# A change to a kernel

A Trainium2 kernel in Tile for eight cores. Each change is traced through the code before it is run; then its result is given, and at the end why.

## The inputs

From the reference program:

~~~python
D_MODEL = 2048
BATCH = 1
SEQ = 512
DEPTH = 2
N_MIXERS = 2
N_FOX = (DEPTH + 1) // 2
N_RWKV = DEPTH // 2
FOX_HEAD_DIM = 64
FOX_HEADS = D_MODEL // FOX_HEAD_DIM
Q_BLOCK = 128
RWKV_HEAD_DIM = 64
RWKV_HEADS = D_MODEL // RWKV_HEAD_DIM
DECAY_LORA = max(32, int(round(1.8 * math.sqrt(D_MODEL) / 32)) * 32)
ICLR_LORA = max(32, int(round(1.8 * math.sqrt(D_MODEL) / 32)) * 32)
VRES_LORA = max(32, int(round(1.3 * math.sqrt(D_MODEL) / 32)) * 32)
N_SHIFT_MIX = 6
NORM_EPS = 1e-6
LNX_EPS = 64e-5
kernel_name = "fox_rwkv7_interleaved_adaln_trunk"
_drawn_inputs = setup_float32
def setup_float32(seed: int = 0) -> dict:
    key = jax.random.key(0)
    ks = iter(jax.random.split(key, 40))
    D, H = D_MODEL, FOX_HEADS
    def nrm(shape, scale):
        return jax.random.normal(next(ks), shape, jnp.float32) * scale
    def uni(shape, lo, hi):
        return jax.random.uniform(next(ks), shape, jnp.float32, minval=lo, maxval=hi)
    return {
        "x": nrm((BATCH, SEQ, D), 1.0),
        "c": nrm((BATCH, D), 1.0),
        "norm_w": 1.0 + nrm((DEPTH, D), 0.02),
        "w_mod": nrm((DEPTH, D, 3 * D), D ** -0.5),
        "b_mod": nrm((DEPTH, 3 * D), 0.02),
        "fox_w_in": nrm((N_FOX, D, 4 * D + H), D ** -0.5),
        "fox_b_f": uni((N_FOX, H), 1.0, 4.0),
        "fox_q_norm_w": 1.0 + nrm((N_FOX, FOX_HEAD_DIM), 0.02),
        "fox_k_norm_w": 1.0 + nrm((N_FOX, FOX_HEAD_DIM), 0.02),
        "fox_w_out": nrm((N_FOX, D, D), D ** -0.5),
        "rwkv_mu": uni((N_RWKV, N_SHIFT_MIX, D), 0.0, 1.0),
        "rwkv_w_in": nrm((N_RWKV, 4, D, D), D ** -0.5),
        "rwkv_w0": uni((N_RWKV, D), -6.0, -1.0),
        "rwkv_w1": nrm((N_RWKV, D, DECAY_LORA), D ** -0.5),
        "rwkv_w2": nrm((N_RWKV, DECAY_LORA, D), 0.5 * DECAY_LORA ** -0.5),
        "rwkv_a0": nrm((N_RWKV, D), 0.1),
        "rwkv_a1": nrm((N_RWKV, D, ICLR_LORA), D ** -0.5),
        "rwkv_a2": nrm((N_RWKV, ICLR_LORA, D), 0.5 * ICLR_LORA ** -0.5),
        "rwkv_v0": nrm((N_RWKV, D), 0.1),
        "rwkv_v1": nrm((N_RWKV, D, VRES_LORA), D ** -0.5),
        "rwkv_v2": nrm((N_RWKV, VRES_LORA, D), 0.5 * VRES_LORA ** -0.5),
        "rwkv_k_k": 0.85 + nrm((N_RWKV, D), 0.02),
        "rwkv_k_a": 1.0 + nrm((N_RWKV, D), 0.02),
        "rwkv_r_k": nrm((N_RWKV, RWKV_HEADS, RWKV_HEAD_DIM), 0.1),
        "rwkv_lnx_w": 1.0 + nrm((N_RWKV, D), 0.02),
        "rwkv_lnx_b": nrm((N_RWKV, D), 0.02),
        "rwkv_w_out": nrm((N_RWKV, D, D), D ** -0.5),
    }
def setup_float32(seed=0):
    import zlib
    import numpy as np
    out = dict(_drawn_inputs(seed))
    spreads = {}
    factors = {'norm_w': 3.114,
     'fox_q_norm_w': 8.0,
     'fox_k_norm_w': 8.0,
     'rwkv_a0': 3.169,
     'rwkv_v0': 2.924,
     'rwkv_lnx_w': 40.631,
     'rwkv_lnx_b': 39.123,
     'rwkv_k_k': 4.902,
     'rwkv_k_a': 2.676}
    for name, (base, spread) in spreads.items():
        noise = np.random.default_rng([zlib.crc32(name.encode()), seed]).standard_normal(out[name].shape)
        drawn = base * np.exp(spread * noise) if base else spread * noise
        out[name] = __import__('jax').numpy.asarray(drawn.astype(out[name].dtype))
    for name, factor in factors.items():
        out[name] = (out[name] * factor).astype(out[name].dtype)
    return out
def setup_inputs():
    return {k: jnp.asarray(v).astype(jnp.bfloat16) for k, v in setup_float32(0).items()}
~~~

## The kernel

This version passes the check below. Parts that the changes do not touch are left out, as marked.

~~~python
import math
import numpy as np
import ml_dtypes
from concourse import mybir
import concourse.bass as bass
BF = mybir.dt.bfloat16
F32 = mybir.dt.float32
F16 = mybir.dt.float16
ALU = mybir.AluOpType
ACT = mybir.ActivationFunctionType
AX = mybir.AxisListType
RG = [list(range(8))]
C8 = ("core_a", "core_b", "hbm")
LNEXP = "natural_log_exp_and_others"
# ... lines 15 to 58 left out
    return np.concatenate(cols, axis=1).astype(ml_dtypes.bfloat16), off
def kernel(tc, ins, outs):
    nc = tc.nc
    V, A, G, T = nc.vector, nc.scalar, nc.gpsimd, nc.tensor
    tab_np, off = _const_table()
    NT = tab_np.shape[1]
    tab = nc.inline_tensor(tab_np, name="const_tab")
    out = outs[0][0]
    def exchange(dst, src, pattern, kind):
        with tc.collective(replica_groups=RG, shared_outs=[dst], sems=1) as cc:
            (r,) = cc.sems
            inc = cc.remote_dma_broadcast_einops(dst, src, remote_sem=r, **{kind: pattern})
            cc.wait_inc(r, inc, acquire=[dst])
    from contextlib import ExitStack
    with tc.sbuf_pool(name="k", bufs=1) as kp, tc.sbuf_pool(name="w", bufs=1) as wp, \
            tc.sbuf_pool(name="fox", bufs=2) as fx, tc.psum_pool(name="ps", bufs=1) as pp:
        es = ExitStack()
        ea = es.enter_context(tc.sbuf_pool(name="early", bufs=2, reuse_waits="tile"))
        def big(shape, dt=BF):
            return fx.tile(shape, dt, name="bigt", tag="A", bufs=6)
        def ps(X, shape=(128, 512), dt=F32, tag="w"):
# ... lines 80 to 120 stand in the diff
        V.memset(lxe[:], 64e-5)
        lnb = kp.tile([128, 1], F32, name="lnb")
        V.memset(lnb[:], 0.5 * math.log(2.0 ** 20))
        col = kp.tile([128, 76], F32, name="col")
        def cols(src, n, a):
            p = ps("B", (128, n), BF)
            T.transpose(p[:], src[:], idb[0:n, 0:n])
# ... lines 128 to 139 stand in the diff
            for k in range(16):
                T.matmul(pm[:, b:b + 1], lhsT=wm0[k // 8][:, k % 8, b * 128:(b + 1) * 128], rhs=cact[:, k:k + 1], start=(k == 0), stop=(k == 15))
        mod0 = kp.tile([128, 4], F32, name="mod0")
        V.tensor_tensor(out=mod0[:], in0=pm[:], in1=col[:, 32:36], op=ALU.add)
        mall = kp.tile([128, 8, 4], F32, name="mall")
        exchange(mall[:], mod0[:], "R p f -> S p R f", "repeat")
        g0 = kp.tile([128, 8, 2], F32, name="g0")
        V.scalar_tensor_tensor(out=g0[:], in0=mall[:, :, 2:4], scalar=1.0, in1=col[:, 16:32].rearrange("p (r b) -> p r b", b=2), op0=ALU.add, op1=ALU.mult)
        V.tensor_copy(out=xs[1][0:1, 0, 0:1], in_=mod0[0:1, 0:1])
        V.tensor_copy(out=xs[1][0:1, 1, 0:1], in_=mod0[0:1, 0:1])
        for t in range(2):
            ld(out=xs[1][:, t, :], in_=xsrc(2 + t))
        fwv = ins["fox_w_in"][0].rearrange("(k p) n -> p k n", p=128)
        fw = []
        for j in range(2):
            fw.append(big([128, 16, 256]))
# ... lines 156 to 161 stand in the diff
        ld(out=wf[:], in_=fwv[:, :, bass.ds(pid * 4 + 8192, 4)])
        bft = kp.tile([1, 4], BF, name="bft")
        ld(out=bft[:], in_=ins["fox_b_f"][0:1, :])
        for j in range(2, 4):
            fw.append(big([128, 16, 256]))
            ld(out=fw[j][:], in_=fwv[:, :, bass.ds(pid * 256 + j * 2048, 256)])
        for i, (l, m) in enumerate(((0, 2), (1, 0), (1, 1), (1, 2))):
            ld(out=rr[2 * i:2 * i + 2, :], in_=ch(ins["b_mod"][l][bass.ds(pid * 256 + m * 2048, 256)]))
        ld(out=rr[8:10, :], in_=ch(ins["norm_w"][1][bass.ds(pid * 256, 256)]))
        for i, n in enumerate(("rwkv_w0", "rwkv_a0", "rwkv_v0", "rwkv_k_k", "rwkv_k_a", "rwkv_r_k", "rwkv_lnx_w", "rwkv_lnx_b")):
# ... lines 172 to 178 stand in the diff
            ld(out=d[:], in_=wmv[l][:, :, bass.ds(pid * 256 + m * 2048, 256)])
            wmr.append(d)
        xo = ea.tile([128, 4, 256], BF, name="xo", bufs=1)
        ld(out=xo[:], in_=ins["x"][0].rearrange("(t p) d -> p t d", p=128)[:, :, bass.ds(pid * 256, 256)])
        wout0 = fx.tile([128, 16, 256], BF, name="wout0", bufs=1)
        ld(out=wout0[:], in_=ins["fox_w_out"][0].rearrange("(k p) n -> p k n", p=128))
        l1w = wp.tile([128, 2, 256], BF, name="l1w")
        for n, o, w in (("rwkv_w1", 0, 96), ("rwkv_a1", 96, 96), ("rwkv_v1", 192, 64)):
            ld(out=l1w[:, :, o:o + w], in_=ins[n][0].rearrange("(k p) n -> p k n", p=128))
        l2w = wp.tile([96, 3, 256], BF, name="l2w")
# ... lines 189 to 200 stand in the diff
            A.activation(out=dst, in_=t1[:], func=ACT.Exp, scale=-0.5)
        hT = ea.tile([128, 16, 512], F16, name="hT", bufs=1)
        junk = ea.tile([128, 1024], BF, name="junk", bufs=1)
        junk2 = ea.tile([128, 1024], BF, name="junk2", bufs=1)
        for hf in range(2):
            ssq = kp.tile([128, 2, 2], F32, name="ssq%d" % hf)
            dg = ea.tile([128, 2, 128], F16, name="dg")
# ... lines 208 to 216 left out
            for k2 in range(8):
                pt = ps("AB"[k2 % 2], (128, 2, 256))
# ... lines 219 to 230 left out
        def proj(X, lhs, rhs, m=128, tag="w"):
            p = ps(X, tag=tag)
            for k in range(16):
                T.matmul(p[0:m, :], lhsT=lhs(k), rhs=rhs(k), start=(k == 0), stop=(k == 15))
            return p
        qk = {}
        for j, nm in ((0, "q"), (1, "k")):
            dst = fx.tile([128, 2, 512], F16, name="qk" + nm, bufs=1)
# ... lines 239 to 241 left out
            for b in range(2):
# ... lines 243 to 245 left out
                pn = ps("B")
                T.matmul(pn[:], lhsT=cb("blk"), rhs=sq[:], start=True, stop=True)
                ln = ea.tile([128, 512], F32, name="ln")
# ... lines 249 to 257 left out
        pb = ps("B", (128, 1))
# ... lines 259 to 264 left out
        V.tensor_copy(out=bf_c[0:68, :], in_=pb[0:68, :])
        fab = ea.tile([68, 512], F32, name="fab", bufs=1)
        fmn = ea.tile([68, 512], F32, name="fmn", bufs=1)
        A.activation(out=fab[:], in_=pf[0:68, :], func=ACT.Abs, bias=bf_c[0:68, :])
        A.activation(out=fab[:], in_=fab[:], func=ACT.Exp, scale=-1.0)
        A.activation(out=fab[:], in_=fab[:], func=ACT.Ln, bias=1.0)
        V.tensor_scalar(out=fmn[:], in0=pf[0:68, :], scalar1=bf_c[0:68, :], scalar2=0.0, op0=ALU.add, op1=ALU.min)
        cum = ea.tile([68, 512], F32, name="cum", bufs=1)
        V.tensor_tensor_scan(out=cum[:], data0=fmn[:], data1=fab[:], initial=0.0, op0=ALU.add, op1=ALU.subtract)
        chi = ea.tile([68, 512], BF, name="chi", bufs=1)
        cmd = ea.tile([68, 512], BF, name="cmd", bufs=1)
        cr = fx.tile([68, 512], BF, name="cr", bufs=1)
        V.tensor_scalar(out=chi[:], in0=cum[:], scalar1=-1.0, scalar2=None, op0=ALU.mult)
        V.scalar_tensor_tensor(out=fmn[:], in0=cum[:], scalar=-1.0, in1=chi[:], op0=ALU.mult, op1=ALU.subtract)
        V.tensor_copy(out=cmd[:], in_=fmn[:])
        V.tensor_copy(out=cr[0:32, :], in_=chi[0:32, :])
        V.tensor_copy(out=cr[32:64, :], in_=cmd[32:64, :])
        V.tensor_tensor(out=cr[64:68, :], in0=fmn[64:68, :], in1=cmd[64:68, :], op=ALU.subtract)
        vT = kp.tile([128, 2, 512], BF, name="vT")
        vtok = fx.tile([128, 4, 256], BF, name="vtok", bufs=1)
        for b in range(2):
            p = proj("A", lambda k: fw[2][:, k, b * 128:(b + 1) * 128], lambda k: hT[:, k, :])
            A.activation(out=vT[:, b, :], in_=p[:], func=ACT.Copy)
            pt = ps("B", (128, 4, 128), BF)
# ... lines 289 to 370 stand in the diff
        HP = [slice(0, 64), slice(64, 128)]
        hlast = kp.tile([128, 2, 2], F16, name="hlast")
        V.memset(hlast[:], 0.0)
        S = kp.tile([128, 2, 64], F32, name="S")
        V.memset(S[:], 0.0)
        Sb0 = kp.tile([128, 2, 64], BF, name="Sb0")
        V.memset(Sb0[:], 0.0)
        state = {"Sb": Sb0}
        def f32t():
# ... lines 380 to 402 stand in the diff
            for t in range(2):
                for c in range(2):
                    T.matmul(pss[:, t:t + 1], lhsT=sqx[:, c, t * 128:(t + 1) * 128], rhs=ones[:, 0:1], start=(c == 0), stop=(c == 1))
            st1 = kp.tile([128, 2], F32, name="st1%d" % hf)
            V.tensor_copy(out=st1[:], in_=pss[:])
            sta = kp.tile([128, 8, 2], F32, name="sta%d" % hf)
            exchange(sta[:], st1[:], "R p f -> S p R f", "repeat")
# ... lines 410 to 418 stand in the diff
            for t in range(2):
                T.matmul(pr1[:, t * 128:(t + 1) * 128], lhsT=r1[:, t:t + 1].broadcast_to([128, 128]), rhs=idf[:], start=True, stop=True)
            hq = wk.tile([128, 2, 258], F16, name="hq", bufs=1)
            V.tensor_copy(out=hq[:, :, 0:2], in_=hlast[:])
            for c in range(2):
                V.tensor_tensor(out=gx[:, c, :], in0=gx[:, c, :], in1=pr1[:], op=ALU.mult)
                V.tensor_scalar(out=hq[:, c, 2:258], in0=gx[:, c, :], scalar1=modr[:, 2 + c:3 + c], scalar2=None, op0=ALU.add)
# ... lines 426 to 429 left out
            def mixof(i):
                m = wk.tile([128, 2, 256], F16, name="mix", bufs=3)
                for c in range(2):
                    V.tensor_scalar(out=m[:, c, :], in0=xx[:, c, :], scalar1=col[:, 46 + 2 * i + c:47 + 2 * i + c], scalar2=None, op0=ALU.mult)
                V.tensor_tensor(out=m[:], in0=m[:], in1=hq[:, :, 2:258], op=ALU.add)
                return m
            def gather(i, m):
                g = big([128, 8, 2, 256], F16)
                exchange(g[:], m[:], "R p b t -> S p R b t", "repeat")
                d[i] = g
# ... lines 440 to 443 left out
            def lora1(m, idx, o, w):
# ... lines 445 to 449 left out
                A.activation(out=lpart[0:w, idx, :], in_=p[0:w, :], func=ACT.Copy)
            gather(2, mixof(2))
            lora1(mixof(1), 0, 0, 96)
            lora1(mixof(4), 1, 96, 96)
            mv = mixof(3)
# ... lines 455 to 478 stand in the diff
                return p
            def lora2(idx, w):
                p = ps(X, (128, 2, 256))
                for b in range(2):
                    T.matmul(p[:, b, :], lhsT=l2w[0:w, idx, b * 128:(b + 1) * 128], rhs=d["hall"][0:w, :, idx, :], start=True, stop=True, skip_group_check=True)
                return p
            def blk(rhs):
                p = ps(X, (128, 2, 256))
                T.matmul(p[:].rearrange("p b t -> p (b t)"), lhsT=cb("blk"), rhs=rhs[:].rearrange("p b t -> p (b t)"), start=True, stop=True)
                return p
# ... lines 489 to 510 stand in the diff
            V.tensor_tensor(out=D[:, :, :, 0:64], in0=cs, in1=ref.broadcast_to([128, 2, 4, 64]), op=ALU.subtract)
            V.tensor_tensor(out=D[:, :, :, 64:65], in0=cum_[:, :, 1:257].rearrange("p b (c t) -> p b c t", t=64)[:, :, :, 63:64], in1=ref, op=ALU.subtract)
            A.activation(out=Ep[:], in_=D[:], func=ACT.Exp, scale=c1)
            A.activation(out=En[:], in_=D[:, :, :, 1:65], func=ACT.Exp, scale=-c1)
            fd = wk.tile([128, 2, 5], F32, name="fd", bufs=1)
            V.tensor_tensor(out=fd[:, :, 0:3], in0=cs[:, :, 1:4, 32], in1=cs[:, :, 0:3, 32], op=ALU.subtract)
# ... lines 517 to 523 stand in the diff
            for b in range(2):
                A.activation(out=kkr[:, b, :], in_=pk[:, b, :], func=ACT.Copy, scale=col[:, 64 + b:65 + b])
                A.activation(out=sq[:, b, :], in_=pk[:, b, :], func=ACT.Square, scale=col[:, 64 + b:65 + b])
                V.tensor_scalar(out=kf[:, b, :], in0=tha[:, b, :], scalar1=ka[:, b:b + 1], scalar2=ka[:, 2 + b:3 + b], op0=ALU.mult, op1=ALU.add)
            V.tensor_tensor(out=kpr[:], in0=pk[:], in1=kf[:], op=ALU.mult)
# ... lines 529 to 543 stand in the diff
                return wk.tile([128, 8, 64], dt, name=nm, bufs=bufs)
            def prod(lhs, rhs):
                p = ps(X, (128, 8, 64))
                for j in range(8):
                    for P in HP:
                        T.matmul(p[P, j, :], lhsT=lhs(P, j), rhs=rhs(P, j), start=True, stop=True, skip_group_check=True)
                return p
            def fm(t):
                return lambda P, j: t[P, j // 4, (j % 4) * 64:(j % 4) * 64 + 64]
# ... lines 553 to 558 stand in the diff
            p = prod(fm(Am), fm(Bm))
            V.tensor_tensor(out=Lm[:], in0=p[:], in1=mb("ls"), op=ALU.mult)
            Lo = {l: wk.tile([128, 8, 64], BF, name="Lo", bufs=3) for l in (2, 4, 8, 16, 32)}
            V.tensor_tensor(out=Lo[2][:], in0=Lm[:], in1=mb("lv2"), op=ALU.mult)
            V.tensor_tensor(out=X_[:], in0=Lm[:], in1=mb("lv1"), op=ALU.mult)
# ... lines 564 to 569 stand in the diff
                A.activation(out=PT[:], in_=p[:], func=ACT.Copy)
                py_ = prod(cm(X_), cm(PT))
                px_ = prod(cm(PT), cm(X_)) if l < 32 else None
# ... lines 573 to 584 stand in the diff
            V.tensor_tensor(out=ce(BF_[:]), in0=ce(Bm[:]), in1=fb, op=ALU.mult)
            V.tensor_tensor(out=ce(KF_[:]), in0=ce(Km[:]), in1=fb, op=ALU.mult)
            for src, dst in ((BF_, Bk), (KF_, Kk), (vv, Vk)):
                p = prod(fm(src), lambda P, j: idq[P, :])
# ... lines 589 to 595 stand in the diff
                V.scalar_tensor_tensor(out=rk[:, b, :], in0=prr[:, b, :], scalar=col[:, 68 + b:69 + b], in1=kpr[:, b, :], op0=ALU.mult, op1=ALU.mult)
            p = blk(rk)
            V.tensor_tensor(out=bon[:], in0=p[:], in1=vv[:], op=ALU.mult)
            p = prod(fm(Bm), fm(Rm))
# ... lines 600 to 605 stand in the diff
                for b in range(2):
                    V.tensor_scalar(out=Sn[:, b, :], in0=S[:, b, :], scalar1=Ft[:, b, 4:5], scalar2=None, op0=ALU.mult)
                    V.tensor_scalar(out=S[:, b, :], in0=S[:, b, :], scalar1=Ft[:, b, 4:5], scalar2=None, op0=ALU.mult)
                Sb = Sn
            py = ps(X, (128, 2, 256), tag="y")
            for c in range(4):
# ... lines 612 to 625 left out
                if not (hf == 1 and c == 3):
# ... lines 627 to 631 left out
                    Sn = wk.tile([128, 2, 64], BF, name="Sb")
                    for b in range(2):
                        V.scalar_tensor_tensor(out=Sn[:, b, :], in0=S[:, b, :], scalar=Ft[:, b, c:c + 1], in1=pd[:, b, :], op0=ALU.mult, op1=ALU.add)
                    for b in range(2):
                        V.scalar_tensor_tensor(out=S[:, b, :], in0=S[:, b, :], scalar=Ft[:, b, c:c + 1], in1=pd[:, b, :], op0=ALU.mult, op1=ALU.add)
                for b in range(2):
                    o = slice(c * 64, (c + 1) * 64)
                    for P in HP:
                        T.matmul(py[P, b, o], lhsT=Sb[P, b, :], rhs=Rm[P, b, o], start=True, stop=False, skip_group_check=True)
# ... lines 641 to 654 stand in the diff
            T.matmul(pc[:].rearrange("p b t -> p (b t)"), lhsT=cb("cen"), rhs=yb[:].rearrange("p b t -> p (b t)"), start=True, stop=True)
            sq = b16t()
            A.activation(out=sq[:], in_=pc[:], func=ACT.Square)
            pvv = blk(sq)
            ln = f32t()
            A.activation(out=ln[:], in_=pvv[:], func=ACT.Ln, scale=1.0 / 64, bias=lxe[:])
            A.activation(out=ln[:], in_=ln[:], func=ACT.Exp, scale=-0.5)
            yg = t2("yg", bufs=1)
            for b in range(2):
                V.scalar_tensor_tensor(out=ln[:, b, :], in0=pc[:, b, :], scalar=col[:, 70 + b:71 + b], in1=ln[:, b, :], op0=ALU.mult, op1=ALU.mult)
                V.scalar_tensor_tensor(out=ln[:, b, :], in0=ln[:, b, :], scalar=col[:, 72 + b:73 + b], in1=bon[:, b, :], op0=ALU.add, op1=ALU.add)
# ... lines 666 to 675 stand in the diff
                    for b in range(2):
# ... lines 677 to 692 stand in the diff
~~~

## The check

Each version is built for the chip and then run in the instruction-level simulator with its race detector on. The run must end, and the outputs must be finite and agree with the reference within bounds. A version can fail by a data race, a semaphore race, a deadlock, NaN or inf, wrong values, a read of memory that it has not written, or a refusal by the build. The simulator fills memory that was never written with NaN and refuses most reads of bytes that still belong to an earlier tile. Tile gives a tile its slot at its first write; tiles of one tag take their slots in the order in which the code first writes them, while other ready work may be reordered; a deadlock over slots is found when the kernel is built.

## Change 1, to the kernel above

~~~diff
--- before.py
+++ after.py
@@ -80,41 +80,37 @@
             return pp.tile(list(shape), dt, name="pst", tag=tag + X, bufs={"w": 3, "y": 1}[tag])
         pid = nc.sync.partition_id()
         ld = nc.sync.dma_start
-        al = nc.scalar.dma_start
         ch = lambda a: a.rearrange("(k p) -> k p", p=128)
         rc = kp.tile([16, 128], BF, name="rc")
         ld(out=rc[:], in_=ch(ins["c"][0]))
         ctab = kp.tile([128, NT], BF, name="ctab")
         cb = lambda n: ctab[:, off[n][0]:off[n][1]]
-        al(out=ctab[:, 0:128], in_=tab[:, 0:128])
+        ld(out=ctab[:, 0:128], in_=tab[:, 0:128])
         rb = kp.tile([20, 128], BF, name="rb")
-        al(out=rb[0:16, :], in_=ch(ins["norm_w"][0]))
+        nc.scalar.preload_act_table_set(LNEXP)
         wmv = [ins["w_mod"][l].rearrange("(k p) n -> p k n", p=128) for l in range(2)]
         wm0 = [big([128, 8, 512]) for _ in range(2)]
         for half in range(2):
             for j in range(2):
                 ld(out=wm0[half][:, :, j * 256:(j + 1) * 256],
                    in_=wmv[0][:, half * 8:half * 8 + 8, bass.ds(pid * 256 + j * 2048, 256)])
+        for half in range(2):
             ld(out=rb[16 + half * 2:18 + half * 2, :], in_=ch(ins["b_mod"][0][bass.ds(pid * 256 + half * 2048, 256)]))
+        ld(out=rb[0:16, :], in_=ch(ins["norm_w"][0]))
         xs = [big([128, 2, 2048]) for _ in range(2)]
         xsrc = lambda t: ins["x"][0][t * 128:(t + 1) * 128, :]
         for t in range(2):
             ld(out=xs[0][:, t, :], in_=xsrc(t))
-        al(out=ctab[:, 128:NT], in_=tab[:, 128:NT])
         rr = kp.tile([40, 128], BF, name="rr")
-        for i, n in enumerate(("fox_q_norm_w", "fox_k_norm_w")):
-            for r in range(2):
-                al(out=rr[38 + i:39 + i, r * 64:r * 64 + 64], in_=ins[n][0:1, :])
-        al(out=rr[10:22, :], in_=ins["rwkv_mu"][0].rearrange("i (k p) -> (i k) p", p=128))
         idb = cb("id")
         idf = kp.tile([128, 128], F32, name="idf")
         V.tensor_copy(out=idf[:], in_=idb)
         idh = kp.tile([128, 128], F16, name="idh")
-        V.tensor_scalar(out=idh[:], in0=idb, scalar1=0.5, scalar2=None, op0=ALU.mult)
+        V.tensor_scalar(out=idh[:], in0=idb, scalar1=1.0, scalar2=None, op0=ALU.mult)
         ones = kp.tile([128, 128], BF, name="ones")
         G.memset(ones[:], 1.0)
-        onesc = kp.tile([128, 1], F32, name="onesc")
-        G.memset(onesc[:], 1.0)
+        zeroc = kp.tile([128, 1], F32, name="zeroc")
+        G.memset(zeroc[:], 0.0)
         eps_t = kp.tile([128, 1], F32, name="eps_t")
         V.memset(eps_t[:], 1e-6)
         lxe = kp.tile([128, 1], F32, name="lxe")
@@ -128,12 +124,12 @@
             V.tensor_copy(out=col[:, a:a + n], in_=p[:])
         cols(rc, 16, 0)
         th = kp.tile([128, 16], F32, name="thc")
-        A.activation(out=th[:], in_=col[:, 0:16], func=ACT.Tanh, scale=0.5)
         cact = kp.tile([128, 16], F16, name="cact")
-        ch2 = kp.tile([128, 16], F32, name="ch2")
-        V.tensor_scalar(out=ch2[:], in0=col[:, 0:16], scalar1=0.5, scalar2=None, op0=ALU.mult)
-        V.scalar_tensor_tensor(out=cact[:], in0=th[:], scalar=1.0, in1=ch2[:], op0=ALU.add, op1=ALU.mult)
-        nc.scalar.preload_act_table_set(LNEXP)
+        V.tensor_scalar(out=th[:], in0=col[:, 0:16], scalar1=-80.0, scalar2=None, op0=ALU.max)
+        A.activation(out=th[:], in_=th[:], func=ACT.Exp, scale=-1.0)
+        V.tensor_scalar(out=th[:], in0=th[:], scalar1=1.0, scalar2=None, op0=ALU.add)
+        V.reciprocal(out=th[:], in_=th[:])
+        V.tensor_tensor(out=cact[:], in0=th[:], in1=col[:, 0:16], op=ALU.mult)
         cols(rb, 20, 16)
         pm = ps("A", (128, 4))
         for b in range(4):
@@ -156,6 +152,12 @@
             if j == 0:
                 V.tensor_copy(out=fw[0][0:1, 0, 0:1], in_=mod0[0:1, 0:1])
                 V.tensor_copy(out=fw[0][0:1, 8, 0:1], in_=mod0[0:1, 0:1])
+            if j == 1:
+                ld(out=ctab[:, 128:NT], in_=tab[:, 128:NT])
+                for i, n in enumerate(("fox_q_norm_w", "fox_k_norm_w")):
+                    for r in range(2):
+                        ld(out=rr[38 + i:39 + i, r * 64:r * 64 + 64], in_=ins[n][0:1, :])
+                ld(out=rr[10:22, :], in_=ins["rwkv_mu"][0].rearrange("i (k p) -> (i k) p", p=128))
             for half in range(2):
                 ld(out=fw[j][:, half * 8:half * 8 + 8, :], in_=fwv[:, half * 8:half * 8 + 8, bass.ds(pid * 256 + j * 2048, 256)])
         wf = ea.tile([128, 16, 4], BF, name="wf", bufs=1)
@@ -172,7 +174,7 @@
             src = ins[n][0]
             if n == "rwkv_r_k":
                 src = src.rearrange("h n -> (h n)")
-            al(out=rr[22 + 2 * i:24 + 2 * i, :], in_=ch(src))
+            ld(out=rr[22 + 2 * i:24 + 2 * i, :], in_=ch(src))
         wmr = []
         for l, m in ((0, 2), (1, 0), (1, 1), (1, 2)):
             d = big([128, 16, 256])
@@ -189,12 +191,15 @@
         for i, (n, w) in enumerate((("rwkv_w2", 96), ("rwkv_a2", 96), ("rwkv_v2", 64))):
             ld(out=l2w[0:w, i, :], in_=ins[n][0])
         rwv = ins["rwkv_w_in"][0].rearrange("j (k p) n -> j p k n", p=128)
-        rw = {}
-        for j in (1, 2, 0, 3):
-            rw[j] = wp.tile([128, 16, 256], BF, name="rw%d" % j)
-            ld(out=rw[j][:], in_=rwv[j])
+        rw = {j: wp.tile([128, 16, 256], BF, name="rw%d" % j) for j in range(4)}
         wout1 = wp.tile([128, 16, 256], BF, name="wout1")
-        ld(out=wout1[:], in_=ins["rwkv_w_out"][0].rearrange("(k p) n -> p k n", p=128))
+        def late_loads(gate):
+            for j in (1, 2, 0, 3):
+                V.tensor_copy(out=rw[j][0:1, 0, 0:1], in_=gate)
+            V.tensor_copy(out=wout1[0:1, 0, 0:1], in_=gate)
+            for j in (1, 2, 0, 3):
+                ld(out=rw[j][:], in_=rwv[j])
+            ld(out=wout1[:], in_=ins["rwkv_w_out"][0].rearrange("(k p) n -> p k n", p=128))
         def rstd(dst, src, n, nm):
             t1 = kp.tile([128, n], F32, name=nm + "a")
             A.activation(out=t1[:], in_=src, func=ACT.Ln, scale=1.0 / 2048, bias=eps_t[:])
@@ -289,82 +294,148 @@
             for t in range(4):
                 T.transpose(pt[:, t, :], vT[:, b, t * 128:(t + 1) * 128], idb)
             V.tensor_copy(out=vtok[:, :, b * 128:(b + 1) * 128], in_=pt[:])
-        ogs = []
-        oall = []
-        def attention(hf):
-            po = ps("A", (128, 2, 256), tag="y")
-            for i in range(hf * 2, hf * 2 + 2):
-                for h in range(4):
-                    b, hp = h // 2, h % 2
-                    P = slice(hp * 64, hp * 64 + 64)
-                    nk = (i + 1) * 128
-                    s = ps("A")
-                    T.matmul(s[:, 0:nk], lhsT=cb("sel%d" % h)[0:68, :], rhs=cr[:, 0:nk], start=True, stop=False)
-                    T.matmul(s[:, nk - 128:nk], lhsT=idb, rhs=cb("caus"), start=False, stop=False)
-                    T.matmul(s[:, 0:nk], lhsT=qk["q"][P, b, i * 128:(i + 1) * 128], rhs=qk["k"][P, b, 0:nk], start=False, stop=True)
-                    nm = fx.tile([128, 1], F32, name="nm", bufs=4)
-                    V.tensor_reduce(out=nm[:], in_=s[:, 0:nk], axis=AX.X, op=ALU.max, negate=True)
-                    pr = fx.tile([128, 512], F16, name="pr", bufs=3)
-                    rsum = fx.tile([128, 1], F32, name="rsum", bufs=4)
-                    A.activation(out=pr[:, 0:nk], in_=s[:, 0:nk], func=ACT.Exp, bias=nm[:], accum_out=rsum[:])
-                    ri = fx.tile([128, 1], F32, name="ri", bufs=4)
-                    V.reciprocal(out=ri[:], in_=rsum[:])
-                    dgi = fx.tile([128, 128], F16, name="dgi", bufs=2)
-                    V.tensor_scalar(out=dgi[:], in0=idh[:], scalar1=ri[:], scalar2=None, op0=ALU.mult)
-                    pt = ps("A")
-                    for kb in range(i + 1):
-                        T.matmul(pt[:, kb * 128:(kb + 1) * 128], lhsT=pr[:, kb * 128:(kb + 1) * 128], rhs=dgi[:], start=True, stop=True)
-                    pT = fx.tile([128, 512], F16, name="pT", bufs=3)
-                    if h < 3:
-                        A.activation(out=pT[:, 0:nk], in_=pt[:, 0:nk], func=ACT.Copy)
-                    else:
-                        V.tensor_copy(out=pT[:, 0:nk], in_=pt[:, 0:nk])
-                    for kb in range(i + 1):
-                        T.matmul(po[P, b, (i % 2) * 128:(i % 2) * 128 + 128], lhsT=vtok[:, kb, h * 64:(h + 1) * 64], rhs=pT[:, kb * 128:(kb + 1) * 128], start=(kb == 0), stop=(kb == i), skip_group_check=True)
+        ogs, oall, pos = [], [], []
+        zs = fx.tile([128, 2, 512], BF, name="zs", bufs=1)
+        def sigmoid(zc):
+            A.activation(out=zc, in_=zc, func=ACT.Exp, scale=-1.0)
+            A.activation(out=zc, in_=zc, func=ACT.Ln, bias=1.0)
+            A.activation(out=zc, in_=zc, func=ACT.Exp, scale=-1.0)
+        def zfox(hf):
+            p = ps("B", (128, 2, 256), tag="y")
+            for b in range(2):
+                for k in range(16):
+                    T.matmul(p[:, b, :], lhsT=fw[3][:, k, b * 128:(b + 1) * 128], rhs=hT[:, k, hf * 256:(hf + 1) * 256], start=(k == 0), stop=(k == 15), skip_group_check=True)
+                    if k % 4 == 3:
+                        yield
+            tz = ea.tile([128, 2, 256], F32, name="ln")
+            V.tensor_scalar(out=tz[:], in0=p[:], scalar1=-80.0, scalar2=None, op0=ALU.max)
+            sigmoid(tz[:])
+            V.tensor_tensor(out=zs[:, :, hf * 256:(hf + 1) * 256], in0=tz[:], in1=p[:], op=ALU.mult)
+            yield
+        units = [(0, [0, 1, 2, 3]), (1, [0, 1]), (1, [2, 3])] + [(i, [h]) for i in (2, 3) for h in range(4)]
+        def score(u):
+            i, hs = units[u]
+            n, nk = len(hs), (i + 1) * 128
+            s = ps("A", (128, n, nk))
+            for j, h in enumerate(hs):
+                b, hp = h // 2, h % 2
+                P = slice(hp * 64, hp * 64 + 64)
+                T.matmul(s[:, j, :], lhsT=cb("sel%d" % h)[0:68, :], rhs=cr[:, 0:nk], start=True, stop=False, skip_group_check=True)
+                T.matmul(s[:, j, nk - 128:nk], lhsT=idb, rhs=cb("caus"), start=False, stop=False, skip_group_check=True)
+                T.matmul(s[:, j, :], lhsT=qk["q"][P, b, i * 128:(i + 1) * 128], rhs=qk["k"][P, b, 0:nk], start=False, stop=True, skip_group_check=True)
+            nm = fx.tile([128, n], F32, name="nm", bufs=3)
+            V.tensor_reduce(out=nm[:], in_=s[:], axis=AX.X, op=ALU.max, negate=True)
+            pr = fx.tile([128, n, nk], F16, name="pr", bufs=3)
+            rsum = fx.tile([128, n], F32, name="rsum", bufs=3)
+            for j in range(n):
+                A.activation(out=pr[:, j, :], in_=s[:, j, :], func=ACT.Exp, bias=nm[:, j:j + 1], accum_out=rsum[:, j:j + 1])
+            return pr, rsum
+        def trans(u, pr, rsum):
+            i, hs = units[u]
+            n, nk = len(hs), (i + 1) * 128
+            ri = fx.tile([128, n], F32, name="ri", bufs=3)
+            V.reciprocal(out=ri[:], in_=rsum[:])
+            dgi = fx.tile([128, n, 128], F16, name="dgi", bufs=2)
+            for j in range(n):
+                V.tensor_scalar(out=dgi[:, j, :], in0=idh[:], scalar1=ri[:, j:j + 1], scalar2=None, op0=ALU.mult)
+            pt = ps("A", (128, n, nk))
+            for j in range(n):
+                for kb in range(i + 1):
+                    T.matmul(pt[:, j, kb * 128:(kb + 1) * 128], lhsT=pr[:, j, kb * 128:(kb + 1) * 128], rhs=dgi[:, j, :], start=True, stop=True, skip_group_check=True)
+            pT = fx.tile([128, n, nk], F16, name="pT", bufs=2)
+            if u % 3 != 2:
+                A.activation(out=pT[:], in_=pt[:], func=ACT.Copy)
+            else:
+                V.tensor_copy(out=pT[:], in_=pt[:])
+            return pT
+        def pvmm(u, pT):
+            i, hs = units[u]
+            if i % 2 == 0 and hs[0] == 0:
+                pos.append(ps("A", (128, 2, 256), tag="y"))
+            for j, h in enumerate(hs):
+                b, hp = h // 2, h % 2
+                P = slice(hp * 64, hp * 64 + 64)
+                for kb in range(i + 1):
+                    T.matmul(pos[-1][P, b, (i % 2) * 128:(i % 2) * 128 + 128], lhsT=vtok[:, kb, h * 64:(h + 1) * 64], rhs=pT[:, j, kb * 128:(kb + 1) * 128], start=(kb == 0), stop=(kb == i), skip_group_check=True)
+        def finish_og(hf):
             og = fx.tile([128, 2, 256], BF, name="og", bufs=2)
-            V.tensor_tensor(out=og[:], in0=po[:], in1=zs[:, :, hf * 256:(hf + 1) * 256], op=ALU.mult)
-            ogs.append(og)
-        def gather_og(hf):
+            V.tensor_tensor(out=og[:], in0=pos[-1][:], in1=zs[:, :, hf * 256:(hf + 1) * 256], op=ALU.mult)
             oa = big([128, 8, 2, 256])
-            exchange(oa[:], ogs[hf][:], "R p b t -> S p R b t", "repeat")
+            exchange(oa[:], og[:], "R p b t -> S p R b t", "repeat")
             oall.append(oa)
-        zs = fx.tile([128, 2, 512], BF, name="zs", bufs=1)
-        for b in range(2):
-            p = proj("B", lambda k: fw[3][:, k, b * 128:(b + 1) * 128], lambda k: hT[:, k, :])
-            tz = ea.tile([128, 512], F32, name="tz")
-            A.activation(out=tz[:], in_=p[:], func=ACT.Tanh, scale=0.5)
-            V.scalar_tensor_tensor(out=zs[:, b, :], in0=tz[:], scalar=1.0, in1=p[:], op0=ALU.add, op1=ALU.mult)
-        attention(0)
-        gather_og(0)
-        prm = ps("B", (128, 8), tag="y")
-        for b in range(8):
-            for k in range(16):
-                T.matmul(prm[:, b:b + 1], lhsT=wmr[b // 2][:, k, (b % 2) * 128:(b % 2) * 128 + 128], rhs=cact[:, k:k + 1], start=(k == 0), stop=(k == 15))
+            return og
+        def attention():
+            sc = score(0)
+            tr = None
+            for u in range(len(units)):
+                nx = score(u + 1) if u + 1 < len(units) else None
+                pT = trans(u, *sc)
+                yield
+                if tr is not None:
+                    pvmm(u - 1, tr)
+                if u == 3:
+                    yield "half"
+                tr, sc = pT, nx
+            pvmm(len(units) - 1, tr)
+            yield "half"
+        def run(*gens):
+            gens = list(gens)
+            while gens:
+                for g in list(gens):
+                    try:
+                        next(g)
+                    except StopIteration:
+                        gens.remove(g)
         modr = kp.tile([128, 8], F32, name="modr")
-        V.tensor_tensor(out=modr[:], in0=prm[:], in1=col[:, 36:44], op=ALU.add)
         g1 = kp.tile([128, 2], F32, name="g1")
-        V.scalar_tensor_tensor(out=g1[:], in0=modr[:, 4:6], scalar=1.0, in1=col[:, 44:46], op0=ALU.add, op1=ALU.mult)
-        pg = ps("B", (128, 256))
-        for b in range(2):
-            T.matmul(pg[:, b * 128:(b + 1) * 128], lhsT=modr[:, 6 + b:7 + b].broadcast_to([128, 128]), rhs=idf[:], start=True, stop=True)
         grow = kp.tile([128, 256], F32, name="grow")
-        V.tensor_copy(out=grow[:], in_=pg[:])
         xoT = fx.tile([128, 2, 512], BF, name="xoT", bufs=1)
-        for b in range(2):
-            pt = ps("B", (128, 4, 128), BF)
-            for t in range(4):
-                T.transpose(pt[:, t, :], xo[:, t, b * 128:(b + 1) * 128], idb)
-            V.tensor_copy(out=xoT[:, b, :], in_=pt[:].rearrange("p t c -> p (t c)"))
-        hb = kp.tile([128, 6], F32, name="hb")
-        V.tensor_scalar(out=hb[:], in0=col[:, 58:64], scalar1=0.5, scalar2=None, op0=ALU.mult)
         ka = kp.tile([128, 4], F32, name="ka")
-        V.tensor_scalar(out=ka[:, 0:2], in0=col[:, 66:68], scalar1=0.5, scalar2=None, op0=ALU.mult)
-        V.tensor_scalar(out=ka[:, 2:4], in0=col[:, 66:68], scalar1=-0.5, scalar2=1.0, op0=ALU.mult, op1=ALU.add)
-        attention(1)
-        gather_og(1)
+        def modrest():
+            V.tensor_copy(out=ka[:, 0:2], in_=col[:, 66:68])
+            V.tensor_scalar(out=ka[:, 2:4], in0=col[:, 66:68], scalar1=-1.0, scalar2=1.0, op0=ALU.mult, op1=ALU.add)
+            for b in range(2):
+                pt = ps("B", (128, 4, 128), BF)
+                for t in range(4):
+                    T.transpose(pt[:, t, :], xo[:, t, b * 128:(b + 1) * 128], idb)
+                A.activation(out=xoT[:, b, :], in_=pt[:].rearrange("p t c -> p (t c)"), func=ACT.Copy)
+                yield
+            prm = ps("B", (128, 8))
+            for b in range(8):
+                for k in range(16):
+                    T.matmul(prm[:, b:b + 1], lhsT=wmr[b // 2][:, k, (b % 2) * 128:(b % 2) * 128 + 128], rhs=cact[:, k:k + 1], start=(k == 0), stop=(k == 15))
+                    if k == 15:
+                        yield
+            V.tensor_tensor(out=modr[:], in0=prm[:], in1=col[:, 36:44], op=ALU.add)
+            V.scalar_tensor_tensor(out=g1[:], in0=modr[:, 4:6], scalar=1.0, in1=col[:, 44:46], op0=ALU.add, op1=ALU.mult)
+            yield
+            pg = ps("B", (128, 256))
+            for b in range(2):
+                T.matmul(pg[:, b * 128:(b + 1) * 128], lhsT=modr[:, 6 + b:7 + b].broadcast_to([128, 128]), rhs=idf[:], start=True, stop=True)
+            A.activation(out=grow[:], in_=pg[:], func=ACT.Copy)
+            yield
+        ga = attention()
+        zg = zfox(0)
+        while True:
+            r = next(ga)
+            for _ in range(4):
+                next(zg, None)
+            if r == "half":
+                break
+        run(zg)
+        og0 = finish_og(0)
+        late_loads(og0[0:1, 0, 0:1])
+        fill = [zfox(1), modrest()]
+        for n in range(4):
+            next(ga)
+            for _ in range(5):
+                if fill and next(fill[0], "end") == "end":
+                    fill.pop(0)
+        for g in fill:
+            run(g)
         es.close()
         wk = es.enter_context(tc.sbuf_pool(name="rwk", bufs=2, reuse_waits="tile"))
-        c1 = -0.5 * math.exp(-0.5)
+        c1 = -math.exp(-0.5)
         ce = lambda a: a.rearrange("p b (c t) -> p b c t", t=64)
         mb = lambda n: cb(n).unsqueeze(1).broadcast_to([128, 8, 64])
         idq = cb("idc")
@@ -380,23 +451,19 @@
             return wk.tile([128, 2, 256], F32, name="f32t", bufs=4)
         def b16t():
             return wk.tile([128, 2, 256], BF, name="b16t", bufs=5)
+        mids = {}
         def mid(hf):
             X = "BA"[hf]
-            d = {}
+            d = mids[hf] = {}
             px = ps(X, (128, 2, 256), tag="y")
             for c in range(2):
                 for r in range(8):
                     for b in range(2):
                         T.matmul(px[:, c, :], lhsT=wout0[:, r * 2 + b, c * 128:(c + 1) * 128], rhs=oall[hf][:, r, b, :], start=(r == 0 and b == 0), stop=(r == 7 and b == 1), skip_group_check=True)
+            yield
             x1T = wk.tile([128, 2, 256], F32, name="x1T", bufs=1)
             for c in range(2):
                 V.scalar_tensor_tensor(out=x1T[:, c, :], in0=px[:, c, :], scalar=modr[:, c:c + 1], in1=xoT[:, c, hf * 256:(hf + 1) * 256], op0=ALU.mult, op1=ALU.add)
-            x1k = wk.tile([128, 2, 256], F32, name="x1k", bufs=2)
-            pt = ps(X, (128, 2, 256))
-            for c in range(2):
-                for t in range(2):
-                    T.transpose(pt[:, t, c * 128:(c + 1) * 128], x1T[:, c, t * 128:(t + 1) * 128], idf[:])
-            A.activation(out=x1k[:], in_=pt[:], func=ACT.Copy)
             sqx = b16t()
             A.activation(out=sqx[:], in_=x1T[:], func=ACT.Square)
             pss = ps(X, (128, 2))
@@ -410,9 +477,16 @@
             gx = f32t()
             for c in range(2):
                 A.activation(out=gx[:, c, :], in_=x1T[:, c, :], func=ACT.Copy, scale=g1[:, c:c + 1])
+            x1k = wk.tile([128, 2, 256], F32, name="x1k", bufs=2)
+            pt = ps(X, (128, 2, 256))
+            for c in range(2):
+                for t in range(2):
+                    T.transpose(pt[:, t, c * 128:(c + 1) * 128], x1T[:, c, t * 128:(t + 1) * 128], idf[:])
+            A.activation(out=x1k[:], in_=pt[:], func=ACT.Copy)
+            d["x1k"] = x1k
+            yield
             sts = kp.tile([128, 2], F32, name="sts%d" % hf)
             V.tensor_reduce(out=sts[:], in_=sta[:].rearrange("p r t -> p t r"), axis=AX.X, op=ALU.add)
-            nc.scalar.preload_act_table_set(LNEXP)
             r1 = kp.tile([128, 2], F32, name="r1%d" % hf)
             rstd(r1[:], sts[:], 2, "r1%d" % hf)
             pr1 = ps(X, (128, 256))
@@ -455,24 +529,33 @@
             lora1(mv, 2, 192, 64)
             lrec = wk.tile([96, 8, 3, 32], BF, name="lrec", bufs=1)
             exchange(lrec[:], lpart[:], "R p j (S t) -> S p R j t", "rearrange")
+            yield
             lsum = wk.tile([96, 3, 32], F32, name="lsum", bufs=1)
             V.tensor_reduce(out=lsum[:], in_=lrec[:].rearrange("p r j t -> p j t r"), axis=AX.X, op=ALU.add)
             lhid = wk.tile([96, 3, 32], BF, name="lhid", bufs=1)
-            A.activation(out=lhid[:, 0, :], in_=lsum[:, 0, :], func=ACT.Tanh)
+            lt = kp.tile([96, 32], F32, name="lt%d" % hf)
+            V.tensor_scalar(out=lt[:], in0=lsum[:, 0, :], scalar1=-40.0, scalar2=None, op0=ALU.max)
+            A.activation(out=lt[:], in_=lt[:], func=ACT.Exp, scale=-2.0)
+            V.tensor_scalar(out=lt[:], in0=lt[:], scalar1=1.0, scalar2=None, op0=ALU.add)
+            V.reciprocal(out=lt[:], in_=lt[:])
+            V.tensor_scalar(out=lhid[:, 0, :], in0=lt[:], scalar1=2.0, scalar2=-1.0, op0=ALU.mult, op1=ALU.add)
             V.tensor_copy(out=lhid[:, 1:3, :], in_=lsum[:, 1:3, :])
             hall = wk.tile([96, 8, 3, 32], BF, name="hall", bufs=2)
             exchange(hall[:], lhid[:], "R p j t -> S p R j t", "repeat")
+            d["hall"] = hall
             gather(3, mv)
             gather(0, mixof(0))
-            gather(5, mixof(5))
-            d["hall"], d["x1k"] = hall, x1k
-            return d
-        def rwkv(hf, d):
+            mz = mixof(5)
+            yield
+            gather(5, mz)
+            yield
+        def rwkv(hf):
             X = "BA"[hf]
+            d = mids[hf]
             def t2(nm, dt=BF, bufs=2):
                 return wk.tile([128, 2, 256], dt, name=nm, bufs=bufs)
             def projh(j, i):
-                p = ps(X, (128, 2, 256))
+                p = ps(X, (128, 2, 256), tag="y")
                 for b in range(2):
                     for k in range(16):
                         T.matmul(p[:, b, :], lhsT=rw[j][:, k, b * 128:(b + 1) * 128], rhs=d[i][:, k // 2, k % 2, :], start=(k == 0), stop=(k == 15), skip_group_check=True)
@@ -489,22 +572,24 @@
             Ep = wk.tile([128, 2, 4, 65], BF, name="Ep", bufs=2)
             En = wk.tile([128, 2, 4, 64], BF, name="En", bufs=1)
             Ft = kp.tile([128, 2, 5], F32, name="Ft%d" % hf)
-            tha = t2("tha", bufs=1)
             p = lora2(0, 96)
             tw = f32t()
             for b in range(2):
-                A.activation(out=tw[:, b, :], in_=p[:, b, :], func=ACT.Tanh, scale=0.5, bias=hb[:, b:b + 1])
+                V.tensor_scalar(out=tw[:, b, :], in0=p[:, b, :], scalar1=col[:, 58 + b:59 + b], scalar2=-80.0, op0=ALU.add, op1=ALU.max)
+            sigmoid(tw[:])
             p = lora2(1, 96)
-            for b in range(2):
-                A.activation(out=tha[:, b, :], in_=p[:, b, :], func=ACT.Tanh, scale=0.5, bias=hb[:, 2 + b:3 + b])
-            p = lora2(2, 64)
-            tv = f32t()
-            for b in range(2):
-                A.activation(out=tv[:, b, :], in_=p[:, b, :], func=ACT.Tanh, scale=0.5, bias=hb[:, 4 + b:5 + b])
+            tha = f32t()
+            for b in range(2):
+                V.tensor_scalar(out=tha[:, b, :], in0=p[:, b, :], scalar1=col[:, 60 + b:61 + b], scalar2=-80.0, op0=ALU.add, op1=ALU.max)
+            sigmoid(tha[:])
+            sa = t2("sa", bufs=1)
+            V.tensor_copy(out=sa[:], in_=tha[:])
+            tha = sa
+            yield
             cum_ = wk.tile([128, 2, 258], F32, name="cumS", bufs=1)
             V.memset(cum_[:, :, 0:1], 0.0)
             for b in range(2):
-                V.tensor_tensor_scan(out=cum_[:, b, 1:257], data0=onesc[:].broadcast_to([128, 256]), data1=tw[:, b, :], initial=0.0, op0=ALU.add, op1=ALU.add)
+                V.tensor_tensor_scan(out=cum_[:, b, 1:257], data0=zeroc[:].broadcast_to([128, 256]), data1=tw[:, b, :], initial=0.0, op0=ALU.add, op1=ALU.add)
             D = wk.tile([128, 2, 4, 65], F32, name="D", bufs=1)
             cs = cum_[:, :, 0:256].rearrange("p b (c t) -> p b c t", t=64)
             ref = cs[:, :, :, 32:33]
@@ -517,7 +602,9 @@
             V.tensor_copy(out=fd[:, :, 3:4], in_=D[:, :, 3, 64:65])
             V.tensor_copy(out=fd[:, :, 4:5], in_=cs[:, :, 0, 32:33])
             A.activation(out=Ft[:], in_=fd[:], func=ACT.Exp, scale=c1)
+            yield
             pk = projh(1, 2)
+            yield
             kkr, sq = b16t(), b16t()
             kkn, Am, Bm, Km, kpr = b16t(), t2("Am"), t2("Bm"), t2("Km"), t2("kpr")
             kf = b16t()
@@ -529,15 +616,13 @@
             pn = blk(sq)
             mx = f32t()
             V.tensor_scalar(out=mx[:], in0=pn[:], scalar1=1e-24, scalar2=None, op0=ALU.max)
-            nc.scalar.preload_act_table_set(LNEXP)
             A.activation(out=mx[:], in_=mx[:], func=ACT.Ln, scale=float(2.0 ** 20))
             rs = b16t()
             A.activation(out=rs[:], in_=mx[:], func=ACT.Exp, scale=-0.5, bias=lnb[:])
             V.tensor_tensor(out=kkn[:], in0=kkr[:], in1=rs[:], op=ALU.mult)
             V.tensor_tensor(out=ce(Am[:]), in0=ce(kkn[:]), in1=Ep[:, :, :, 0:64], op=ALU.mult)
             na = b16t()
-            V.tensor_scalar(out=na[:], in0=tha[:], scalar1=-0.5, scalar2=-0.5, op0=ALU.mult, op1=ALU.add)
-            V.tensor_tensor(out=na[:], in0=na[:], in1=kkn[:], op=ALU.mult)
+            V.scalar_tensor_tensor(out=na[:], in0=tha[:], scalar=-1.0, in1=kkn[:], op0=ALU.mult, op1=ALU.mult)
             V.tensor_tensor(out=ce(Bm[:]), in0=ce(na[:]), in1=En[:], op=ALU.mult)
             V.tensor_tensor(out=ce(Km[:]), in0=ce(kpr[:]), in1=En[:], op=ALU.mult)
             def m4(nm, dt=BF, bufs=2):
@@ -553,6 +638,7 @@
             def cm(t):
                 return lambda P, j: t[P, j, :]
             Lm, X_, Y, MT, QB, QK = m4("Lm", bufs=1), m4("X", bufs=1), m4("Y"), m4("MT"), m4("QB"), m4("QK")
+            yield
             p = prod(fm(Bm), fm(Am))
             V.tensor_tensor(out=Y[:], in0=p[:], in1=mb("lvt1"), op=ALU.mult)
             V.tensor_tensor(out=Y[:], in0=Y[:], in1=mb("idc"), op=ALU.add)
@@ -564,6 +650,7 @@
             V.tensor_tensor(out=X_[:], in0=X_[:], in1=mb("idc"), op=ALU.add)
             for l in (4, 8, 16, 32):
                 G.tensor_tensor(out=Lo[l][:], in0=Lm[:], in1=mb("lv%d" % l), op=ALU.mult)
+            yield
             for l in (2, 4, 8, 16, 32):
                 p = prod(cm(Lo[l]), cm(Y))
                 PT = m4("PT", bufs=1)
@@ -573,12 +660,21 @@
                 V.tensor_tensor(out=Y[:], in0=py_[:], in1=Y[:], op=ALU.add)
                 if px_ is not None:
                     V.tensor_tensor(out=X_[:], in0=px_[:], in1=X_[:], op=ALU.add)
+                yield
+            yield "levels"
             pv = projh(2, 3)
+            yield
+            p = lora2(2, 64)
+            tv = f32t()
+            for b in range(2):
+                V.tensor_scalar(out=tv[:, b, :], in0=p[:, b, :], scalar1=col[:, 62 + b:63 + b], scalar2=-80.0, op0=ALU.add, op1=ALU.max)
+            sigmoid(tv[:])
             vv = t2("vv")
             dd = f32t()
             V.tensor_tensor(out=dd[:], in0=vT[:, :, hf * 256:(hf + 1) * 256], in1=pv[:], op=ALU.subtract)
-            V.scalar_tensor_tensor(out=dd[:], in0=tv[:], scalar=1.0, in1=dd[:], op0=ALU.add, op1=ALU.mult)
-            V.scalar_tensor_tensor(out=vv[:], in0=dd[:], scalar=0.5, in1=pv[:], op0=ALU.mult, op1=ALU.add)
+            V.tensor_tensor(out=dd[:], in0=tv[:], in1=dd[:], op=ALU.mult)
+            V.tensor_tensor(out=vv[:], in0=dd[:], in1=pv[:], op=ALU.add)
+            yield
             BF_, KF_ = b16t(), b16t()
             Bk, Kk, Vk = m4("Bk"), m4("Kk"), m4("Vk")
             fb = Ft[:, :, 0:4].unsqueeze(3).broadcast_to([128, 2, 4, 64])
@@ -589,7 +685,9 @@
                 A.activation(out=dst[:], in_=p[:], func=ACT.Copy)
             p = prod(fm(Km), fm(Am))
             V.tensor_tensor(out=MT[:], in0=p[:], in1=mb("us"), op=ALU.mult)
+            yield
             prr = projh(0, 0)
+            yield
             Rm, bon, rk = t2("Rm"), t2("bon"), b16t()
             V.tensor_tensor(out=ce(Rm[:]), in0=ce(prr[:]), in1=Ep[:, :, :, 1:65], op=ALU.mult)
             for b in range(2):
@@ -600,6 +698,15 @@
             V.tensor_tensor(out=QB[:], in0=p[:], in1=mb("ui"), op=ALU.mult)
             p = prod(fm(Km), fm(Rm))
             V.tensor_tensor(out=QK[:], in0=p[:], in1=mb("ui"), op=ALU.mult)
+            yield
+            pz = projh(3, 5)
+            yield
+            zc = f32t()
+            V.tensor_scalar(out=zc[:], in0=pz[:], scalar1=-80.0, scalar2=None, op0=ALU.max)
+            sigmoid(zc[:])
+            zs1 = t2("zs1", bufs=1)
+            V.tensor_tensor(out=zs1[:], in0=zc[:], in1=pz[:], op=ALU.mult)
+            yield "chain"
             Sb = state["Sb"]
             if hf == 1:
                 Sn = wk.tile([128, 2, 64], BF, name="Sb")
@@ -641,14 +748,8 @@
                         T.matmul(py[P, b, o], lhsT=Vk[P, b * 4 + c, :], rhs=QK[P, b * 4 + c, :], start=False, stop=False, skip_group_check=True)
                         T.matmul(py[P, b, o], lhsT=Us[P, b, :], rhs=QB[P, b * 4 + c, :], start=False, stop=True, skip_group_check=True)
                 Sb = Sn
-            pz = projh(3, 5)
-            zc = f32t()
-            V.tensor_scalar(out=zc[:], in0=pz[:], scalar1=-80.0, scalar2=None, op0=ALU.max)
-            A.activation(out=zc[:], in_=zc[:], func=ACT.Exp, scale=-1.0)
-            A.activation(out=zc[:], in_=zc[:], func=ACT.Ln, bias=1.0)
-            A.activation(out=zc[:], in_=zc[:], func=ACT.Exp, scale=-1.0)
-            zs1 = t2("zs1", bufs=1)
-            V.tensor_tensor(out=zs1[:], in0=zc[:], in1=pz[:], op=ALU.mult)
+                yield
+            state["Sb"] = Sb
             yb = b16t()
             A.activation(out=yb[:], in_=py[:], func=ACT.Copy)
             pc = ps(X, (128, 2, 256))
@@ -666,10 +767,7 @@
             V.tensor_tensor(out=yg[:], in0=ln[:], in1=zs1[:], op=ALU.mult)
             ya = big([128, 8, 2, 256])
             exchange(ya[:], yg[:], "R p b t -> S p R b t", "repeat")
-            state["Sb"] = Sb
-            return ya
-        def final(hf, d, ya):
-            X = "BA"[hf]
+            yield "yg"
             for t in range(2):
                 pf2 = ps(X, (128, 256))
                 for r in range(8):
@@ -677,16 +775,47 @@
                         T.matmul(pf2[:], lhsT=ya[:, r, b, t * 128:(t + 1) * 128], rhs=wout1[:, r * 2 + b, :], start=(r == 0 and b == 0), stop=(r == 7 and b == 1))
                 xo2 = wk.tile([128, 256], F32, name="xo2", bufs=1)
                 V.tensor_tensor(out=xo2[:], in0=pf2[:], in1=grow[:], op=ALU.mult)
-                x2 = wk.tile([128, 256], BF, name="x2")
+                x2 = wk.tile([128, 256], BF, name="x2", bufs=1)
                 V.tensor_tensor(out=x2[:], in0=xo2[:], in1=d["x1k"][:, t, :], op=ALU.add)
                 fa = big([128, 8, 256])
                 exchange(fa[:], x2[:], "R p f -> S p R f", "repeat")
                 row = (hf * 2 + t) * 128
                 nc.sync.dma_start(out=out[row:row + 128, :], in_=fa[:].rearrange("p r f -> p (r f)"))
-        d0 = mid(0)
-        d1 = mid(1)
-        ya0 = rwkv(0, d0)
-        ya1 = rwkv(1, d1)
-        final(0, d0, ya0)
-        final(1, d1, ya1)
+        def upto(g, tag):
+            while next(g) != tag:
+                pass
+        def mix(g, tag, h, htag):
+            a = b = False
+            while not (a and b):
+                if not a:
+                    a = next(g) == tag
+                if not b:
+                    b = next(h) == htag
+        m0, m1 = mid(0), mid(1)
+        next(m0)
+        for _ in range(2):
+            next(ga)
+        next(m0)
+        upto(ga, "half")
+        finish_og(1)
+        next(m0)
+        next(m0)
+        next(m1)
+        r0 = rwkv(0)
+        next(r0)
+        next(m1)
+        for _ in range(4):
+            next(r0)
+        next(m1)
+        next(m0)
+        next(r0)
+        next(m1)
+        next(m1)
+        upto(r0, "levels")
+        r1 = rwkv(1)
+        mix(r0, "chain", r1, "levels")
+        mix(r0, "yg", r1, "chain")
+        upto(r1, "yg")
+        run(r0)
+        run(r1)
         es.close()
~~~

### Trace

1. The hunks in order.
   - Prologue: the scalar-queue loads move to `ld`; `idh` goes from 0.5 to 1.0; `onesc` becomes `zeroc`.
   - `cact` is built from Exp and reciprocal.
   - The rest of `ctab`, and rows 10:22 and 38:40 of `rr`, load at `j == 1`; rows 22:38 move to `ld`.
   - `rw` and `wout1` load in `late_loads`, gated by `og0`.
   - Attention becomes a generator over 11 `units`; `zfox` and `modrest` fill in; `hb` goes.
   - `mid` and `rwkv` become generators, `projh` moves to tag `y`, `final` is merged, and a driver interleaves all of it. Tags touched include `A` (6 slots), `f32t` (4), `b16t` (5), `mix` (3), PSUM `w` (3) and `y` (1) per letter.

2. Prologue. Is anything read before its load? `cols(rc)` and `idf` need only `ctab[:, 0:128]`, taking "id" as the first table; the offset table is among the left-out lines. `rb` rows 0:16 and 16:20 are loaded before `cols(rb, 20, 16)`. The fw0 load waits for `mod0`, and `ctab[:, 128:NT]` now stands behind it in the code. `mod0` needs `wm0`, `rb`, `cact` and the identity, all issued ahead, so no loop forms.

3. Algebra.
   - Before, `zs` was (1+tanh(z/2))z = 2·silu, cancelled by `idh` = 0.5. Now `zs` is silu and `idh` is 1.
   - Decay: the sum of (1+tanh) with -0.5·e^-0.5 becomes a sum of sigmoid with -e^-0.5. The scan (0+state)+sigmoid is right.
   - `ka`: 1-ka+ka·σ equals the old 1-ka/2+ka·tanh/2. `na` is -σ·kkn. `dd` is σ(vT-pv), then +pv.
   - `lt`: 2/(1+e^-2x)-1 is tanh. The clamps -80 and -40 both bound the exponential at e^80, about 5.5e34, finite in fp32.
   - The column indices hold: `rr` row 22 maps to col 58, so 58, 60 and 62 are w0, a0 and v0.

4. Attention indices. Units are (0, four heads), (1, two), (1, two), then eight single heads. The widest `s` is 4·128, 2·256 or 512 fp32 columns: one bank each. In `score`, head j's three matmuls finish before head j+1's `start=True` clears the bank's bits; the Trainium skill's PSUM page says the bits go and the data stays, so finished groups survive. `accum_out` and `nm` are column slices, fully written.

5. Attention trips. u=0: `score(1)`, `trans(0)`, yield. u=1: `pvmm(0)` opens `pos` in `yA`. u=3: after its yield `pvmm(2)` completes i=1, then "half". `zfox(0)` has written `zs[:, :, 0:256]` before `finish_og(0)` reads it. u=4: `pvmm(3)`, i=2 and head 0, opens the second `pos`, which waits for `og0`'s multiply, emitted earlier. Last: u=10, `pvmm(10)`, "half", then `finish_og(1)`. `pT` with two slots holds u and u-1 exactly, and `pr` with three holds at most u and u+1 in code order.

6. Does anything read the closed `early` pool? `zfox(1)` and `modrest` are drained before `es.close()`, the rest of `modrest` by `for g in fill: run(g)`. In SBUF, the remaining attention steps touch only `fx` and `kp` tiles and `ctab`. `hT`, `xo` and `ln` are done.

7. `late_loads`. Each `rw[j]` and `wout1` gets a one-element write from `og0`, then its full load, which Tile orders as a write after a write. The first reader, `projh(1, 2)`, is traced later. `og0` does not need these weights.

8. Phases. `mid` has five yields and the driver calls five per half. `r0` first runs after m0's fourth, which sets `d["hall"]`; d[2], d[3] and d[0] exist by then, and d[5] comes with the fifth, before `projh(3, 5)`. `r1 = kp.tile` inside `mid` is a local name and does not clash with `r1 = rwkv(1)`.

9. Tag `A`: can six slots deadlock? oa0 and oa1 follow fw2 and fw3. g2_0, g3_0, g0_0 and g2_1 take the `wmr` slots, free after `modrest`. g5_0 and g3_1 take oa0's and oa1's, free after each `px`. g0_1 takes g2_0's, read by `pk` in r0's third phase, already emitted. g5_1 finds g3_0, g0_0, g2_1, g5_0, g3_1 and g0_1 live. Its slot needs `pv = projh(2, 3)`, which the code emits later, after "levels".

10. Is that a cycle? `pv` needs g3_0, `rw[2]` and `yB`. `yB`'s holder is `pk`, whose last reader is `kpr`. None of these needs g5_1. No tile written by m1 after g5_1 precedes `pv` in a shared tag: mz_1 holds one `mix` slot and no further `mix` follows. So `pv` can go ahead while g5_1 waits. The removed driver already traced all of `mid(1)` before `rwkv(0)` freed any gather, so later releases were needed there too. ya0 follows g5_1 and takes a slot that r1's `pk`, `prr` or `pz` has freed.

11. PSUM `y`. On B: `zfox(0)`, `zfox(1)`, `px`, `pk`, `pv`, `prr`, `pz`, `py`; each one's last reader is emitted before the next. On A: the two `pos`, m1's `px`, then r1's tiles; `finish_og(1)` precedes `next(m1)`. `w` tiles are local to phases except `prm`, held while attention uses only A.

12. `f32t` and `b16t`. In order: gx0, tw, tha, gx1, mx; mx takes gx0's slot, whose last use is in m0's third phase. tv and dd take tw's and tha's. r0 phase 4 writes kkr, sq, kf, rs, kkn, na: na is sixth of five, and sq is free after `blk`. `mix`: mz_0 stays live during m1's third phase, leaving two slots. mix2_1 is released by its own gather, and mix1_1 and mix4_1 by `lora1`, whose matmuls are left out.

13. Single-buffer tiles. r1 starts after r0's "levels", so `sa`, `En`, `X`, `Lm`, `PT`, `D` and `cumS` are finished with. `zs1`: r0 reaches "yg" on its fifth step after "chain", while r1 writes its own on its seventh after "levels". `hall` and `x1k` have two slots for two halves. `Sb = state["Sb"]` in r1 runs after r0 has set it.

14. Operands: every Vector instruction here has at most one PSUM tensor input (`og`, `zs`, `dd`, `vv`). GpSimd touches only SBUF. Space: `dgi` grows by about 1.5 KiB, while `pT`, `tz` and `x2` shrink.

15. The riskiest access is g5_1's slot wait, met by a `pv` independent of it through `pv = projh(2, 3)`. The left-out lines could still hold a use of `onesc`, or of `idh` outside `trans`, but nothing printed shows one. No fault follows from the printed code; the forecast is a pass.

Verdict before the run: it passes the check (chance of passing: 77 in 100).

### Result

The version failed with a data race.

~~~text
concourse.bass_interp.WorkerRaceCondition: Worker process crashed during simulation: 1 (exit code 1), 2 (exit code 1), 3 (exit code 1), 4 (exit code 1), 5 (exit code 1), 6 (exit code 1), 7 (exit code 1), 8 (exit code 1)
Worker 1 raised bass_rust.PsumBankConflict: PSUM bank conflict (core 0): PE WRITE(pst_658) and the earlier PE WRITE(pst_658) both use PSUM bank 5, partitions 0-31, and nothing orders them: the earlier instruction is PE instruction #574 and engine PE is only synchronized with PE instructions through #528. PSUM collision: two Tensor Engine matmuls from different row tiles (stationary operands at SBUF partitions 0 and 64, tiling mode 64x128) write the same PSUM bank quadrant (partitions 0-127 and 0-127) without ordering. The PE array runs different row tiles of one tiling mode concurrently; on tr [cut]
Prior Instruction I-661 :  PE Matmult out=[dt.float32@pst_658_set:[[512, 128], [1, 128]]] in=[dt.float16@qkk_499_set:[[1024, 64], [1, 128]], dt.float16@qkq_444_set:[[1024, 64], [1, 128]]] start_tensor_calc=False stop_tensor_calc=True tile_size=(64, 128) tile_position=(0, 0) ldweights=False  layer=timed_kernel
Current Instruction I-664 :  PE Matmult out=[dt.float32@pst_658_set+128:[[512, 128], [1, 128]]] in=[dt.float16@qkk_499_set+65536:[[1024, 64], [1, 128]], dt.float16@qkq_444_set+65536:[[1024, 64], [1, 128]]] start_tensor_calc=False stop_tensor_calc=True tile_size=(64, 128) tile_position=(64, 0) ldweights=False  layer=timed_kernel
Prior Instruction Traceback:
File "kernel.py", line 420, in kernel
r = next(ga)
File "kernel.py", line 368, in attention
sc = score(0)
File "kernel.py", line 325, in score
T.matmul(s[:, j, :], lhsT=qk["q"][P, b, i * 128:(i + 1) * 128], rhs=qk["k"][P, b, 0:nk], start=False, stop=True, skip_group_check=True)
~~~

## Trying a fix

PE instructions I-661 and I-664 both write `pst_658`, bank 5. The first has row tile (0, 0) and column offset 0; the second has (64, 0) and offset 128. The message is cut after "on tr". In `score(0)`, `units[0]` puts heads 0 to 3 into one `s`. `P` starts at partition 0 for even heads and 64 for odd ones, so the final q-k matmuls of heads 0 and 1 are different row tiles in one bank, over the same output partitions. The two full-height matmuls between them give no ordering. The `units` line set this off; both units of i=1 have the same slip. A bank must hold heads of one parity. Regrouping keeps packing and the score slot count.

~~~diff
--- before.py
+++ after.py
@@ -313,5 +313,5 @@
             V.tensor_tensor(out=zs[:, :, hf * 256:(hf + 1) * 256], in0=tz[:], in1=p[:], op=ALU.mult)
             yield
-        units = [(0, [0, 1, 2, 3]), (1, [0, 1]), (1, [2, 3])] + [(i, [h]) for i in (2, 3) for h in range(4)]
+        units = [(i, hs) for i in (0, 1) for hs in ([0, 2], [1, 3])] + [(i, [h]) for i in (2, 3) for h in range(4)]
         def score(u):
             i, hs = units[u]
@@ -374,5 +374,5 @@
                 if tr is not None:
                     pvmm(u - 1, tr)
-                if u == 3:
+                if u == 4:
                     yield "half"
                 tr, sc = pT, nx
~~~

Each packed `s` now uses one row tile: partitions 0-63 for heads 0 and 2, 64-127 for heads 1 and 3. There are twelve units, so `pvmm(3)` completes i=1 at u=4, where "half" now stands. Seven plain yields still follow, as before, so the driver's counts hold. `s` needs at most one bank. The main risk is a second fault hidden in the later interleaving of `mid` and `rwkv`, which this run never reached. Chance of passing: 66 in 100.

The patched version passed the check.

The run confirms that pairing heads 0 and 2, and 1 and 3, clears the reported pair, and that nothing else fails the check; the patched version was not run on a chip. The patch cures the fault. It gives up the four-head tile of i=0: 12 units instead of 11. So "Regrouping keeps packing" holds for pairs only. "Each packed `s` now uses one row tile" holds for the q-k matmuls only: `sel` and `caus` still use more than 64 rows. "A bank must hold heads of one parity" is stricter than the rule, which also allows an order between the two writes. That the two matmuls between the pair give no ordering is the detector's verdict, not a result from a chip. The two hunks ran together, so neither is proven alone.

## Why change 1 failed

The rule that decides the case is on the Trainium skill's PSUM page: TensorE writes from different row tiles of one tiling mode must not meet unordered in one bank and quadrant. Between two TensorE instructions that write one tile, Tile adds nothing beyond queue order. Before the change, `s = ps("A")` ran once per head, so two heads' q-k matmuls never shared a live tile, and the waits of tile reuse kept them apart in a reused bank.

On a chip, the page measured error 1004 for such writes of four or more columns; these have 128. Here head 1's `sel` (68 rows) and `caus` (128 rows) matmuls are issued between the pair. Whether an overlap survives them is not run and not stated, so harm is unclear.

The trace in hindsight. Step 4 missed the fault. It said "head j's three matmuls finish before head j+1's `start=True` clears the bank's bits", and so tested only the `has_written` rule. The start partitions of the stationary operands were never compared, although `P = slice(hp * 64, hp * 64 + 64)` and `s[:, j, :]` stood side by side in the code under review. The removed code was the hint: it took a fresh score tile for each head.

Step 14 checked the legality of Vector and GpSimd operands and left TensorE out. Step 15 then named a slot wait as the riskiest access and passed over the bank sharing. Its sentence that no fault follows from the printed code was false, since `units` and `score` are both printed.

Step 12 has a smaller error: `tv` and `dd` do not come next after `mx` in `f32t`. The first `mix` call steps `r1` once between r0's `pv` and r0's `tv`, so r1's `tw` and `tha` are written first. It played no part in this failure, and the patched version keeps that order. The slot order of tag `A` in step 9 up to g5_1, the phase counts of step 8 and the 1.5 KiB growth of `dgi` in step 14 hold for the failing version.

To carry over. When a change packs several matmul outputs into one PSUM bank, list for each matmul the start partition of its stationary operand: different row tiles of one tiling mode need different banks, disjoint output quadrants or an order between the writes that is more than queue order.
